# TensorE filler matmuls: a sweep over moving-operand addresses in the post-norm wait and after the last feed-forward

A Trainium2 kernel in raw Bass, reviewed for correctness before it was run.

## The reference

~~~python
import math
import jax
import jax.numpy as jnp
from jax import lax
import numpy as np
D_MODEL = 2048
BATCH = 1
SEQ = 256
DEPTH = 2
N_META = 16
CHUNK = 64
Q_BLOCK = 128
NORM_EPS = 1e-6
A_HEADS = 8
A_HEAD_DIM = 128
A_Q_RANK = 512
A_KV_RANK = 256
IDX_HEADS = 16
IDX_DIM = 64
TOPK_MAX = 256
TOPK_FRAC = 4
B_HEADS = 8
B_HEAD_DIM = 128
CONV_K = 4
C_HEADS = 8
C_QK_DIM = 256
C_V_DIM = 512
ROT_BASE = 10000.0
D_FF = -(-8 * D_MODEL // (3 * 256)) * 256
A_WIDTH = A_HEADS * A_HEAD_DIM
B_WIDTH = B_HEADS * B_HEAD_DIM
HY_IN_SIZES = (A_Q_RANK, A_KV_RANK, IDX_DIM, IDX_HEADS, 3 * B_WIDTH, B_WIDTH, B_HEADS, B_HEADS)
HY_IN_COLS = sum(HY_IN_SIZES)
C_QK_WIDTH = C_HEADS * C_QK_DIM
C_V_WIDTH = C_HEADS * C_V_DIM
RET_IN_SIZES = (C_QK_WIDTH, C_QK_WIDTH, C_V_WIDTH, C_V_WIDTH)
RET_IN_COLS = sum(RET_IN_SIZES)
N_EVEN = (DEPTH + 1) // 2
N_ODD = DEPTH // 2
kernel_name = 'hybrid_dsa_gdn_retention_trunk'
def _split(x, sizes):
    out, start = [], 0
    for s in sizes:
        out.append(x[..., start:start + s])
        start += s
    return out
def _rms(x):
    xf = x.astype(jnp.float32)
    return xf * lax.rsqrt(jnp.mean(xf * xf, axis=-1, keepdims=True) + NORM_EPS)
def rmsnorm(x, gain):
    return (_rms(x) * gain.astype(jnp.float32)).astype(x.dtype)
def l2norm(x):
    xf = x.astype(jnp.float32)
    return (xf * lax.rsqrt(jnp.sum(xf * xf, axis=-1, keepdims=True) + NORM_EPS)).astype(x.dtype)
def _to_chunks(a):
    front = (-N_META) % CHUNK
    a = jnp.pad(a, [(0, 0), (front, 0)] + [(0, 0)] * (a.ndim - 2))
    b, tp = a.shape[:2]
    a = a.reshape((b, tp // CHUNK, CHUNK) + a.shape[2:])
    return jnp.moveaxis(a, 3, 1)
def _from_chunks(a, t):
    b, h, n, c, d = a.shape
    a = a.reshape(b, h, n * c, d)[:, :, n * c - t:]
    return jnp.moveaxis(a, 1, 2)
def _causal_conv(x, w):
    c = x.shape[-1]
    return lax.conv_general_dilated(
        x, w.reshape(CONV_K, 1, c).astype(x.dtype), window_strides=(1,),
        padding=[(CONV_K - 1, 0)], dimension_numbers=('NWC', 'WIO', 'NWC'),
        feature_group_count=c)
def _rotate_pairs(x, pos):
    d = x.shape[-1]
    inv = 1.0 / (ROT_BASE ** jnp.linspace(0.0, 1.0, d // 2, dtype=jnp.float32))
    ang = pos.astype(jnp.float32)[:, None] * inv[None, :]
    cos, sin = jnp.cos(ang)[:, None, :], jnp.sin(ang)[:, None, :]
    x1 = x[..., 0::2].astype(jnp.float32)
    x2 = x[..., 1::2].astype(jnp.float32)
    y = jnp.stack([x1 * cos - x2 * sin, x1 * sin + x2 * cos], axis=-1)
    return y.reshape(x.shape).astype(x.dtype)
def dsa_attention(c_q, c_kv, k_idx_raw, w_idx_raw, q_norm, w_uq, w_qidx, kv_norm, w_ukv,
                  kidx_norm, n_ctx):
    b, t, _ = c_q.shape
    cq = rmsnorm(c_q, q_norm)
    q = (cq @ w_uq).reshape(b, t, A_HEADS, A_HEAD_DIM)
    q_idx = (cq @ w_qidx).reshape(b, t, IDX_HEADS, IDX_DIM)
    kv = (rmsnorm(c_kv, kv_norm) @ w_ukv).reshape(b, t, A_HEADS, 2 * A_HEAD_DIM)
    k, v = kv[..., :A_HEAD_DIM], kv[..., A_HEAD_DIM:]
    k_idx = rmsnorm(k_idx_raw, kidx_norm).astype(jnp.float32)
    w_idx = w_idx_raw.astype(jnp.float32) * (IDX_HEADS * IDX_DIM) ** -0.5
    top_k = min(TOPK_MAX, n_ctx // TOPK_FRAC)
    scale = A_HEAD_DIM ** -0.5
    n_blk = -(-t // Q_BLOCK)
    pad = n_blk * Q_BLOCK - t
    key_pos = jnp.arange(t)
    def blocks(a):
        a = jnp.pad(a, [(0, 0), (0, pad)] + [(0, 0)] * (a.ndim - 2))
        return jnp.moveaxis(a.reshape((b, n_blk, Q_BLOCK) + a.shape[2:]), 1, 0)
    def one_block(args):
        blk, q_b, qi_b, wi_b = args
        q_pos = blk * Q_BLOCK + jnp.arange(Q_BLOCK)
        causal = key_pos[None, :] <= q_pos[:, None]
        dots = jax.nn.relu(jnp.einsum('bqhd,bsd->bqhs', qi_b.astype(jnp.float32), k_idx))
        score = jnp.einsum('bqh,bqhs->bqs', wi_b, dots)
        score = jnp.where(causal[None], score, -jnp.inf)
        _, sel = lax.top_k(score, top_k)
        valid = sel <= q_pos[None, :, None]
        k_sel = jax.vmap(lambda kk, ii: kk[ii])(k, sel)
        v_sel = jax.vmap(lambda vv, ii: vv[ii])(v, sel)
        logits = jnp.einsum('bqhd,bqkhd->bqhk', q_b, k_sel).astype(jnp.float32) * scale
        logits = jnp.where(valid[:, :, None, :], logits, -jnp.inf)
        p = jax.nn.softmax(logits, axis=-1).astype(v.dtype)
        return jnp.einsum('bqhk,bqkhd->bqhd', p, v_sel)
    out = lax.map(one_block, (jnp.arange(n_blk), blocks(q), blocks(q_idx), blocks(w_idx)))
    out = jnp.moveaxis(out, 0, 1).reshape(b, n_blk * Q_BLOCK, A_WIDTH)
    return out[:, :t]
def _chunk_gated_delta(q, k, v, beta, g):
    f32 = jnp.float32
    t = q.shape[1]
    qc, kc, vc = (_to_chunks(a.astype(f32)) for a in (q, k, v))
    bc = _to_chunks(beta[..., None])[..., 0]
    gcum = jnp.cumsum(_to_chunks(g[..., None])[..., 0], axis=-1)
    lower = jnp.tril(jnp.ones((CHUNK, CHUNK), bool))
    strict = jnp.tril(jnp.ones((CHUNK, CHUNK), bool), -1)
    decay = jnp.exp(jnp.where(lower, gcum[..., :, None] - gcum[..., None, :], -jnp.inf))
    kb = kc * bc[..., None]
    a_mat = jnp.where(strict, jnp.einsum('bhnid,bhnjd->bhnij', kb, kc) * decay, 0.0)
    eye = jnp.eye(CHUNK, dtype=f32)
    t_mat = lax.linalg.triangular_solve(eye + a_mat, jnp.broadcast_to(eye, a_mat.shape),
                                        left_side=True, lower=True, unit_diagonal=True)
    u = t_mat @ (vc * bc[..., None])
    w = t_mat @ (kb * jnp.exp(gcum)[..., None])
    qk = jnp.einsum('bhnid,bhnjd->bhnij', qc, kc) * decay
    qg = qc * jnp.exp(gcum)[..., None]
    kd = kc * jnp.exp(gcum[..., -1:] - gcum)[..., None]
    g_last = jnp.exp(gcum[..., -1])
    def step(state, xs):
        u_i, w_i, qg_i, qk_i, kd_i, gl_i = xs
        v_new = u_i - w_i @ state
        o_i = qg_i @ state + qk_i @ v_new
        state = state * gl_i[..., None, None] + jnp.swapaxes(kd_i, -1, -2) @ v_new
        return state, o_i
    b, h = qc.shape[:2]
    state0 = jnp.zeros((b, h, B_HEAD_DIM, B_HEAD_DIM), f32)
    xs = tuple(jnp.moveaxis(a, 2, 0) for a in (u, w, qg, qk, kd, g_last))
    _, o = lax.scan(step, state0, xs)
    return _from_chunks(jnp.moveaxis(o, 0, 2), t)
def gated_deltanet(qkv, z, beta_raw, a_raw, conv_w, a_log, dt_bias, o_norm):
    b, t, _ = qkv.shape
    f32 = jnp.float32
    qkv = jax.nn.silu(_causal_conv(qkv, conv_w))
    q, k, v = _split(qkv, (B_WIDTH, B_WIDTH, B_WIDTH))
    shp = (b, t, B_HEADS, B_HEAD_DIM)
    q = l2norm(q.reshape(shp)) * B_HEAD_DIM ** -0.5
    k = l2norm(k.reshape(shp))
    v = v.reshape(shp)
    beta = jax.nn.sigmoid(beta_raw.astype(f32))
    g = -jnp.exp(a_log.astype(f32)) * jax.nn.softplus(a_raw.astype(f32) + dt_bias.astype(f32))
    o = _chunk_gated_delta(q, k, v, beta, g)
    o = rmsnorm(o, o_norm) * jax.nn.silu(z.reshape(shp).astype(f32))
    return o.reshape(b, t, B_WIDTH).astype(qkv.dtype)
def _chunk_retention(q, k, v):
    f32 = jnp.float32
    t = q.shape[1]
    qc, kc, vc = (_to_chunks(a.astype(f32)) for a in (q, k, v))
    log_gamma = jnp.log(1.0 - 2.0 ** (-5.0 - jnp.arange(C_HEADS, dtype=f32)))
    pos = jnp.arange(CHUNK, dtype=f32)
    rel = pos[:, None] - pos[None, :]
    dmask = jnp.where(rel >= 0, jnp.exp(jnp.maximum(rel, 0.0)[None] * log_gamma[:, None, None]), 0.0)
    scores = jnp.einsum('bhnid,bhnjd->bhnij', qc, kc) * dmask[None, :, None]
    o_intra = scores @ vc
    q_decay = jnp.exp((pos + 1.0)[None, :] * log_gamma[:, None])
    k_decay = jnp.exp((CHUNK - 1.0 - pos)[None, :] * log_gamma[:, None])
    chunk_decay = jnp.exp(CHUNK * log_gamma)
    qd = qc * q_decay[None, :, None, :, None]
    kd = kc * k_decay[None, :, None, :, None]
    def step(r, xs):
        qd_i, kd_i, v_i = xs
        o_i = qd_i @ r
        r = r * chunk_decay[None, :, None, None] + jnp.swapaxes(kd_i, -1, -2) @ v_i
        return r, o_i
    b, h = qc.shape[:2]
    r0 = jnp.zeros((b, h, C_QK_DIM, C_V_DIM), f32)
    _, o_inter = lax.scan(step, r0, tuple(jnp.moveaxis(a, 2, 0) for a in (qd, kd, vc)))
    return _from_chunks(o_intra + jnp.moveaxis(o_inter, 0, 2), t)
def hybrid_mixer(h, w_in, q_norm, w_uq, w_qidx, kv_norm, w_ukv, kidx_norm,
                 conv_w, a_log, dt_bias, o_norm, w_out, n_ctx):
    c_q, c_kv, k_idx, w_idx, qkv, z, beta_raw, a_raw = _split(h @ w_in, HY_IN_SIZES)
    o_a = dsa_attention(c_q, c_kv, k_idx, w_idx, q_norm, w_uq, w_qidx, kv_norm, w_ukv,
                        kidx_norm, n_ctx)
    o_b = gated_deltanet(qkv, z, beta_raw, a_raw, conv_w, a_log, dt_bias, o_norm)
    return jnp.concatenate([o_a, o_b], axis=-1) @ w_out
def retention_mixer(h, w_in, w_out):
    b, t, _ = h.shape
    q, k, v, gate = _split(h @ w_in, RET_IN_SIZES)
    pos = jnp.arange(t)
    q = _rotate_pairs(q.reshape(b, t, C_HEADS, C_QK_DIM), pos)
    k = _rotate_pairs(k.reshape(b, t, C_HEADS, C_QK_DIM), pos) * C_QK_DIM ** -0.5
    o = _chunk_retention(q, k, v.reshape(b, t, C_HEADS, C_V_DIM))
    o = _rms(o).astype(h.dtype).reshape(b, t, C_V_WIDTH)
    return (jax.nn.silu(gate) * o) @ w_out
def swiglu(h, w_gate, w_up, w_down):
    return (jax.nn.silu(h @ w_gate) * (h @ w_up)) @ w_down
def setup_inputs(seed: int = 0) -> dict:
    key = jax.random.key(seed)
    keys = iter(jax.random.split(key, 32))
    f32 = jnp.float32
    def normal(shape, scale):
        return jax.random.normal(next(keys), shape, f32) * scale
    def gain(shape):
        return 1.0 + normal(shape, 0.02)
    ne, no = N_EVEN, N_ODD
    a_log = jnp.log(jax.random.uniform(next(keys), (ne, B_HEADS), f32, 1.0, 16.0))
    dt = jnp.exp(jax.random.uniform(next(keys), (ne, B_HEADS), f32,
                                    math.log(1e-3), math.log(1e-1)))
    return {
        'x': normal((BATCH, SEQ, D_MODEL), 1.0),
        'meta_tokens': normal((N_META, D_MODEL), 1.0),
        'mix_norm_pre': gain((DEPTH, D_MODEL)),
        'mix_norm_post': gain((DEPTH, D_MODEL)),
        'ffn_norm_pre': gain((DEPTH, D_MODEL)),
        'ffn_norm_post': gain((DEPTH, D_MODEL)),
        'hy_w_in': normal((ne, D_MODEL, HY_IN_COLS), D_MODEL ** -0.5),
        'dsa_q_norm': gain((ne, A_Q_RANK)),
        'dsa_w_uq': normal((ne, A_Q_RANK, A_WIDTH), A_Q_RANK ** -0.5),
        'dsa_w_qidx': normal((ne, A_Q_RANK, IDX_HEADS * IDX_DIM), A_Q_RANK ** -0.5),
        'dsa_kv_norm': gain((ne, A_KV_RANK)),
        'dsa_w_ukv': normal((ne, A_KV_RANK, 2 * A_WIDTH), A_KV_RANK ** -0.5),
        'dsa_kidx_norm': gain((ne, IDX_DIM)),
        'gdn_conv_w': normal((ne, CONV_K, 3 * B_WIDTH), CONV_K ** -0.5),
        'gdn_a_log': a_log,
        'gdn_dt_bias': dt + jnp.log(-jnp.expm1(-dt)),
        'gdn_o_norm': gain((ne, B_HEAD_DIM)),
        'hy_w_out': normal((ne, A_WIDTH + B_WIDTH, D_MODEL), (A_WIDTH + B_WIDTH) ** -0.5),
        'ret_w_in': normal((no, D_MODEL, RET_IN_COLS), D_MODEL ** -0.5),
        'ret_w_out': normal((no, C_V_WIDTH, D_MODEL), C_V_WIDTH ** -0.5),
        'ffn_w_gate': normal((DEPTH, D_MODEL, D_FF), D_MODEL ** -0.5),
        'ffn_w_up': normal((DEPTH, D_MODEL, D_FF), D_MODEL ** -0.5),
        'ffn_w_down': normal((DEPTH, D_FF, D_MODEL), D_FF ** -0.5),
    }
def reference(x, meta_tokens, mix_norm_pre, mix_norm_post, ffn_norm_pre, ffn_norm_post,
              hy_w_in, dsa_q_norm, dsa_w_uq, dsa_w_qidx, dsa_kv_norm, dsa_w_ukv, dsa_kidx_norm,
              gdn_conv_w, gdn_a_log, gdn_dt_bias, gdn_o_norm, hy_w_out,
              ret_w_in, ret_w_out, ffn_w_gate, ffn_w_up, ffn_w_down):
    b, seq, _ = x.shape
    meta = jnp.broadcast_to(meta_tokens[None].astype(x.dtype), (b, N_META, D_MODEL))
    h = jnp.concatenate([meta, x], axis=1)
    for layer in range(DEPTH):
        i = layer // 2
        u = rmsnorm(h, mix_norm_pre[layer])
        if layer % 2 == 0:
            u = hybrid_mixer(u, hy_w_in[i], dsa_q_norm[i], dsa_w_uq[i], dsa_w_qidx[i],
                             dsa_kv_norm[i], dsa_w_ukv[i], dsa_kidx_norm[i], gdn_conv_w[i],
                             gdn_a_log[i], gdn_dt_bias[i], gdn_o_norm[i], hy_w_out[i], seq)
        else:
            u = retention_mixer(u, ret_w_in[i], ret_w_out[i])
        h = h + rmsnorm(u, mix_norm_post[layer])
        u = swiglu(rmsnorm(h, ffn_norm_pre[layer]), ffn_w_gate[layer], ffn_w_up[layer],
                   ffn_w_down[layer])
        h = h + rmsnorm(u, ffn_norm_post[layer])
    return h[:, N_META:]
_drawn_inputs = setup_inputs
def setup_inputs(seed=0):
    import zlib
    import numpy as np
    out = dict(_drawn_inputs(seed))
    spreads = {}
    factors = {'ffn_norm_post': 2.968, 'dsa_kv_norm': 4.69, 'gdn_o_norm': 8.0}
    for name, (base, spread) in spreads.items():
        noise = np.random.default_rng([zlib.crc32(name.encode()), seed]).standard_normal(out[name].shape)
        drawn = base * np.exp(spread * noise) if base else spread * noise
        out[name] = jnp.asarray(drawn.astype(out[name].dtype))
    for name, factor in factors.items():
        out[name] = (out[name] * factor).astype(out[name].dtype)
    return out
~~~

## The kernel before

This version passed the check below.

Parts that the change does not touch are left out, as marked.

~~~python
from contextlib import ExitStack
import numpy as np
import concourse.bass as bass
from concourse import mybir
F32 = mybir.dt.float32
F32R = mybir.dt.float32r
ACT = mybir.ActivationFunctionType
ALU = mybir.AluOpType
AX = mybir.AxisListType
P = 128
D = 2048
META = 16
SEQ = 256
T = META + SEQ
KC = D // P
DFF = 5632
HEADS = 8
EPS = 1e-6
BLK = [(0, 128), (128, 128), (256, 16)]
ROW = [(0, 128), (128, 256), (384, 272)]
ROWS_W = 656
TOPK = 64
IDX_HEADS = 16
IDX_DIM = 64
CH = 91
NCH = 3
LP = CH * NCH
LEVELS = 7
WHOLE = 5
HALF = DFF // P // 2
SUB = HALF // 2
QB = [(0, 91), (91, 91), (182, 90)]
QROW = [(0, 91), (91, 182), (273, 272)]
KROW = [(0, 0, 272), (272, 91, 181), (453, 182, 90)]
RROW = [(0, 0, 256), (256, 112, 144)]
R_TAIL = T - 32
REL_W = 400 + 4 * 16
MASKED = -1.0e30
NONCAUSAL = -3.0e38
TAKEN = -3.4e38
TAKEN_EDGE = -3.3e38
def stage_table():
    table, at = {}, [0, 0, 0]
    for name, *sizes in (
            ("latent", 8, 16, 8), ("mixer", 6 * HEADS + 18, 11 * HEADS + 40, 6 * HEADS + 24),
# ... lines 46 to 50 left out
            ("up3", 2 * HALF, 4 * HALF, 2 * HALF), ("down3", HALF, 2 * HALF, 8), ("end", 0, 0, 0)):
        table[name] = tuple(at)
        at = [x + y for x, y in zip(at, sizes)]
    return table
def added_after(norm, q, op):
    return 12 * (norm // 2 - 1) + 3 * q + op + 1
THIRD = ("up0", "ret_in", "up2")
# ... lines 58 to 60 left out
LAG = 3
INDEX_Q = (12, 24, 12)
# ... lines 63 to 67 left out
N_DOTS = FULL1 + IDX_HEADS
INDEX_AT = {(1, 0): (0, 1)}
# ... lines 70 to 73 left out
TOP_AT = {(1, 9 + m): [(0, m)] for m in range(TOPK // 8 - 1)}
# ... lines 75 to 83 left out
EARLY_K = [0, 1, 2, 3, 4, 8, 9, 10, 11, 12, 13, 14]
LATE_K = [5, 6, 7, 15]
EARLY_W = len(EARLY_K) * P
# ... lines 87 to 103 left out
LAST_AT, SLOT_FREE = last_table()
# ... lines 105 to 109 left out
def trunk(nc, a, out):
    ctx = ExitStack()
    st = stage_table()
    with ctx:
        def sb(name, shape, dt=F32, c=ctx):
            return c.enter_context(nc.sbuf_tensor(name, shape, dt))
        def sem(name):
            return ctx.enter_context(nc.semaphore(name))
# ... lines 118 to 124 left out
        sb("w_front", [P, 8])
        w_hi = sb("w_hi", [P, 2, 16 * P], F32R)
        sb("w_between", [P, 32])
        w_lo = sb("w_lo", [P, 2, 16 * P], F32R)
        sb("w_rear", [P, 40])
        with ExitStack() as turned:
# ... lines 131 to 150 left out
        with ExitStack() as first:
# ... lines 152 to 171 left out
            pick = sb("pick", [P, HEADS], F32, first)
            cols = sb("cols", [CH, 4, NCH, HEADS], F32, first)
            conv_in = sb("conv_in", [P, 3, 3 + T], F32, first)
            conv_acc = sb("conv_acc", [P, 3, T], F32, first)
# ... lines 176 to 190 left out
        with ExitStack() as second:
            with ExitStack() as whole:
                mid = sb("mid", [P, 64 * SEQ], F32R, whole)
            sb("mid_front", [P, 56 * SEQ], F32R, second)
            fourth_raw = sb("fourth_raw", [P, 8 * SEQ], F32, second)
            ffn_g = sb("ffn_g", [P, 2, T], F32, second)
            ffn_m = sb("ffn_m", [P, 2, T], F32, second)
# ... lines 198 to 202 left out
            with ExitStack() as late:
                gain_row = sb("gain_row", [P, D], F32, late)
            q_rot = sb("q_rot", [P, 2, SEQ], F32, second)
            k_rot = sb("k_rot", [P, 2, T], F32, second)
            k_tail = sb("k_tail", [P, 2, P], F32, second)
            rot_a = sb("rot_a", [P, 2, T], F32, second)
            ret_sq = sb("ret_sq", [P, 4, SEQ], F32, second)
            ret_r = sb("ret_r", [P, SEQ], F32, second)
        mid_hi = mid[:, 0:32 * SEQ]
        mid_lo = mid[:, 32 * SEQ:64 * SEQ]
        def mid_at(layer, low, j):
            if layer == 0:
                return 640 * j + (288 if low else 0)
            return (32 * SEQ + 32 if low else 64) + j * SEQ
        X_FRONT = 56
        def x_of(x, t0):
            if t0 == 0:
                return x[:, :, 0:T]
            return x[:, :, :].rearrange("p c t -> p (c t)")[:, X_FRONT:X_FRONT + KC * SEQ].rearrange(
                "p (c t) -> p c t", c=KC)
        u_rows = flat[:, 0:2 * D].rearrange("p (b d) -> p b d", b=2)
# ... lines 224 to 234 left out
        c2 = [0]
        at = carve(c2, [CH, NCH, CH])
        at_l = carve(c2, [CH, NCH, CH])
        qk = carve(c2, [CH, NCH, CH])
# ... lines 239 to 260 left out
        v_t = carve(c4, [P, T])
        ret_g = carve(c4, [P, 4, SEQ])
        ps = ctx.enter_context(nc.psum_tensor("ps", [P, 8, 512], F32))
        BK_SUM, BK_D0, BK_D1, BK_0, BK_1, BK_2, BK_3 = 2, 2, 3, 4, 5, 6, 7
        h_in = [sem(f"h_in{i}") for i in range(4)]
        gains_in = sem("gains_in")
# ... lines 267 to 302 left out
        LA = Steps(sem("lat_act"), "squared rooted hi_q hi_kv beta_exp exp a_exp ln decayed")
        LP_ = Steps(sem("lat_pe"), "summed index_w columns")
        LV = Steps(sem("lat_dve"), "pairs recip norm_q norm_kv lo shifted dt max abs one packed softplus nea decay "
# ... lines 306 to 310 left out
        TV = Steps(sem("top_dve"), " ".join(f"m{i} r{i}" for i in range(TOPK // 8)) + " chosen")
# ... lines 312 to 315 left out
        CV = Steps(sem("conv_dve"), "t00 t01 t02 t03 t10 t11 t12 t13 t20 t21 t22 t23")
        CA = Steps(sem("conv_act"), "silu0 silu1 silu2 gate")
        DP = Steps(sem("dsa_pe"), "logits vturned turned attended")
        DV = Steps(sem("dsa_dve"), "scored maxed recips y_lo")
        DA = Steps(sem("dsa_act"), "vt exped probs values turned y_hi")
        GP = Steps(sem("gdn_pe"), "spread scores turned tm0 "
                   + " ".join(f"y{i} z{i} t{i}" for i in range(1, WHOLE))
                   + " y5 z5 zt5 y6 zt6 w v0 k0 v1 k1 v2 o2")
        GA = Steps(sem("gdn_act"), "ln rnorm decayed decmat tm0 "
                   + " ".join(f"y{i} tt{i}" for i in range(1, WHOLE)) + " y5 y6 w vn0 vn1 vn2")
        GV = Steps(sem("gdn_dve"), "select kq kb arg masked mats at0 tt0 rows "
# ... lines 327 to 331 left out
        GG = Steps(sem("gdn_pool"), " ".join(f"lev{i}" for i in range(1, LEVELS) if i != WHOLE))
        FP = Steps(sem("gate_pe"), "osum")
        FA = Steps(sem("gate_act"), "o ln rnorm y_hi")
        FV = Steps(sem("gate_dve"), "om0 om1 y_lo")
        RP = Steps(sem("ret_pe"), "vt0 vt1 vt2 vt3 scores o osum")
        RV = Steps(sem("ret_dve"), "s s2 recip gr y y_lo")
        RA = Steps(sem("ret_act"), "dmask vr0 vr1 k_tail vr2 vr3 g0 g1 osq g2 rooted g3 y_hi")
        RG = Steps(sem("ret_pool"), "q k pair sum")
# ... lines 340 to 350 left out
        ROWS_END = {5: 0, 10: 1, 16: 2, 21: 3}
# ... lines 352 to 355 left out
        FFN_W = SUB * P
        FULL = 16 * P
        HALF_W = 8 * P
# ... lines 359 to 466 left out
        CONSTS1 = 2 * 16
        FROM = [0, 0, 0, 0, 0, META, META, META]
        def token_blocks(norm):
            return [(0, P), (T - P, P), (P, T - 2 * P)] if FROM[norm] == 0 else [(META, P), (T - P, P)]
        def square_slot(norm, k):
            part = [ffn_g, ffn_m, k_rot, rot_a][k // 2 % 4] if norm else [sq, conv_acc][k // 2 % 2]
            return part[:, k % 2, FROM[norm]:T]
        @block.tensor
        def _(pe):
            def mm(o, lhs, rhs, start, stop):
                return nc.tensor.matmul(o, lhs, rhs, start=start, stop=stop)
            def multiply(o, slot, w0, n, xh, xl, start=True, stop=True, before=None, behind=None, piece=None,
                         ahead=None):
                for k in range(n):
                    if piece is not None and w0 + k == 8:
                        pe.wait_ge(lo_ready, 2 * piece + 2)
                    wh = w_hi[:, slot, (w0 + k) * P:(w0 + k + 1) * P]
                    wl = w_lo[:, slot, (w0 + k) * P:(w0 + k + 1) * P]
                    if before:
                        before(k)
                    mm(o, wh, xh(k), start and k == 0, False)
                    mm(o, wh, xl(k), False, False)
                    if ahead and k == n - 1:
                        ahead()
                    last = mm(o, wl, xh(k), False, stop and k == n - 1)
                    if piece is not None and w0 + k == 7:
                        last.then_inc(products, 1)
                    if behind:
                        behind(k)
                return last
            def open_tile(piece, tile):
                pe.wait_ge(lo_ready, 2 * piece + 1)
                if not (isinstance(tile, int) and tile < 2):
                    pe.wait_ge(drained, tile - 1)
            def sum_of(norm, k):
                t0 = FROM[norm]
                pe.wait_ge(squared, KC * norm + k + 1)
                first = isinstance(k, int) and k == 0
                if first and norm:
                    pe.wait_ge(r_ready, norm)
                mm(ps[:, BK_SUM, t0:T], ones[:], square_slot(norm, k), first,
                   isinstance(k, int) and k == KC - 1).then_inc(summed, 1)
            def keep_warm(n):
                for _ in range(n):
                    mm(ps[:, BK_2, 0:P], ones[:], ident[:], True, True)
            def sum_all(norm, t0):
                pe.wait_ge(summed, KC * norm + KC - 2)
                pe.wait_ge(r_ready, norm)
                for b, (c, _) in enumerate(token_blocks(norm)):
                    mm(ps[:, BK_SUM + b, 0:1], sq_sum[:, c:c + P], ones[:, 0:1], True, False)
                pe.wait_ge(squared, KC * norm + KC - 1)
                for b, (c, _) in enumerate(token_blocks(norm)):
                    mm(ps[:, BK_SUM + b, 0:1], sq[:, 0, c:c + P], ones[:, 0:1], False, False)
                keep_warm(1)
                pe.wait_ge(squared, KC * norm + KC)
                for b, (c, _) in enumerate(token_blocks(norm)):
                    last = mm(ps[:, BK_SUM + b, 0:1], sq[:, 1, c:c + P], ones[:, 0:1], False, True)
                last.then_inc(summed, 2)
                keep_warm(3)
                pe.wait_ge(r_ready, norm + 1)
                for b, (c, n) in enumerate(token_blocks(norm)):
                    last = mm(ps[:, BK_3, c:c + n], r_col[0:n, b:b + 1].to_broadcast([n, P]), ident[0:n, 0:n],
                              True, True)
                last.then_inc(spread, 1)
                if norm < 7:
                    keep_warm(9)
            def fresh_hi(norm, k, t0):
                o = ps[:, BK_0, t0:T]
                pe.wait_ge(x_hi_ready, KC * (norm // 2) + k + 1)
                mm(o, w_hi[:, 0, k * P:(k + 1) * P], x_of(x_hi, t0)[:, k], k == 0, False)
                mm(o, w_lo[:, 0, k * P:(k + 1) * P], x_of(x_hi, t0)[:, k], False, False)
            def fresh_lo(norm, k, t0):
                pe.wait_ge(x_lo_ready, KC * (norm // 2) + k + 1)
                return mm(ps[:, BK_0, t0:T], w_hi[:, 0, k * P:(k + 1) * P], x_of(x_lo, t0)[:, k],
                          False, k == KC - 1)
            def fresh_pair(base):
                behind, t0 = 10, FROM[0]
                pe.wait_ge(lo_ready, 2 * base + 1)
                for k in range(KC + behind):
                    j = k - behind
                    if j == 0:
                        pe.wait_ge(lo_ready, 2 * (base + 1) + 1)
                    if k == 8:
                        pe.wait_ge(lo_ready, 2 * base + 2)
                    if j == 8:
                        pe.wait_ge(lo_ready, 2 * (base + 1) + 2)
                    if k < KC:
                        fresh_hi(0, k, t0)
                        half = fresh_lo(0, k, t0)
                        if k in (7, KC - 1):
                            half.then_inc(products, 1)
                        sum_of(0, k)
                    if j >= 0:
                        last = multiply(ps[:, BK_1, t0:T], 1, j, 1, lambda _: x_hi[:, j, t0:T],
                                        lambda _: x_lo[:, j, t0:T], j == 0, j == KC - 1)
                last.then_inc(products, 2)
            def fresh_three(stage, norm, t0):
                base = st[stage][0]
                pe.wait_ge(lo_ready, 2 * base + 1)
                for k in range(KC + 2):
                    j, n = k - 1, k - 2
                    if k < KC:
                        if k == 8:
                            pe.wait_ge(lo_ready, 2 * base + 2)
                        fresh_hi(norm, k, t0)
                    if 0 <= j < KC:
                        if j % 8 == 0:
                            pe.wait_ge(lo_ready, 2 * (base + 1) + 1 + j // 8)
                        pair = multiply(ps[:, BK_1, t0:T], 1, j, 1, lambda _: x_of(x_hi, t0)[:, j],
                                        lambda _: x_of(x_lo, t0)[:, j], j == 0, j == KC - 1)
                        if j == 7:
# ... lines 578 to 580 left out
                    if n >= 0:
                        if n == 0:
                            pe.wait_ge(third_lo_ready, 2 * THIRD.index(stage) + 2)
                        cut, o = slice(n * P, (n + 1) * P), ps[:, BK_2, t0:T]
                        mm(o, third_hi[:, cut], x_of(x_hi, t0)[:, n], n == 0, False)
                        mm(o, third_hi[:, cut], x_of(x_lo, t0)[:, n], False, False)
# ... lines 587 to 655 left out
            for _ in range(24):
                mm(ps[:, BK_2, 0:P], conv_acc[:, 2, 0:P], conv_acc[:, 2, 0:P], True, True)
            pe.wait_ge(ones_in, 16)
            from_x("latent", 4, norm=0)
# ... lines 660 to 761 left out
            def gdn_spread(i, f):
                pe.wait_ge(GV.sem, GV.after("select", i))
                mm(ps[:, BK_2, 0:LP + 1], ones_two[:], gsel_two[:, 0, :], True, True)
                mm(ps[:, BK_3, 0:LP + 1], ones_two[:], gsel_two[:, 1, :], True, True).then_inc(GP.sem, 1)
            def gdn_scores(i):
# ... lines 767 to 772 left out
            def gdn_turn(i):
# ... lines 774 to 776 left out
                for n in range(NCH):
                    nc.tensor.transpose(ps[0:CH, BK_2, n * P:(n + 1) * P], kq[:, 0, c(n)], ident[:])
                for n in range(NCH):
                    last = nc.tensor.transpose(ps[0:CH, BK_3, n * P:(n + 1) * P], qkv[:, 2, c(n)], ident[:])
# ... lines 781 to 799 left out
            def gdn_t(i, l):
# ... lines 801 to 803 left out
                for n in range(NCH):
                    last = nc.tensor.transpose(ps[0:CH, BK_2, c(n)], tm[:, n], ident[0:CH, 0:CH])
                last.then_inc(GP.sem, 1)
            def gdn_y(i, l, ready=True):
# ... lines 808 to 811 left out
                for n in range(NCH):
# ... lines 813 to 816 left out
                    else:
                        z, m = 1 << l, min(1 << l, CH - (1 << l))
                        last = mm(ps[0:m, BK_1, n * z:n * z + z], at[0:z, n, z:z + m], tm[0:z, n, 0:z], True, True)
                last.then_inc(GP.sem, 1)
            def gdn_z(i, l, ready=True):
                if ready:
                    gdn_z_ready(i, l)
                if l >= WHOLE:
                    z, m = 1 << l, min(1 << l, CH - (1 << l))
                    low = slice(z, z + m)
                    if l > WHOLE:
                        for n in range(NCH):
                            last = mm(ps[0:CH, BK_2, n * m:n * m + m], ym[:, n], tt[:, n, low], True, True)
                        last.then_inc(GP.sem, 1)
                        return
# ... lines 832 to 834 left out
                    for n in range(NCH):
                        last = mm(ps[0:z, BK_2, n * m:n * m + m], ym[low, n, 0:z], tt[low, n, low], True, True)
                    last.then_inc(GP.sem, 1)
                    return
# ... lines 839 to 855 left out
            def gdn_o(i, n):
# ... lines 857 to 859 left out
                if n < NCH - 1:
                    mm(ps[:, BK_2, 0:P], kd[:, n], v_new[:, n], True, True).then_inc(GP.sem, 1)
                last = mm(ps[:, BK_0, c(n)], v_new[:, n], qk[:, n], n == 0, True)
                if n == NCH - 1:
# ... lines 864 to 987 left out
            def columns():
                pe.wait_ge(LV.sem, LV.after("scan2"))
                for w in range(2):
                    for n in range(NCH):
                        c0 = (w * NCH + n) * HEADS
                        last = nc.tensor.transpose(ps[0:CH, BK_2, c0:c0 + HEADS], gb8[:, w, n * CH:(n + 1) * CH],
                                                   ident[0:HEADS, 0:HEADS])
                last.then_inc(LP_.sem, 1)
# ... lines 996 to 1100 left out
            def down_rows(n):
                base, _, tile0 = st[f"down{n}"]
                def unit(q, b):
# ... lines 1104 to 1107 left out
                    o = ps[:, rows_bank(d, b), 0:512]
                    mm(o, mid[:, at_hi:at_hi + P], w_hi[:, q // 4 % 2, cut], k == 0, False)
                    mm(o, mid[:, at_lo:at_lo + P], w_hi[:, q // 4 % 2, cut], False, False)
                    return mm(o, mid[:, at_hi:at_hi + P], w_lo[:, q // 4 % 2, cut], False, k == HALF - 1)
                def part(v, b):
                    d = v // 11
# ... lines 1114 to 1134 left out
            def ffn(layer, norm):
                t0 = FROM[norm]
                w = T - t0
                for half in range(2):
# ... lines 1139 to 1143 left out
                    out_proj(f"down{n}", 2, SUB, FFN_W,
                             lambda k: mid[:, mid_at(0, False, k):mid_at(0, False, k) + w],
                             lambda k: mid[:, mid_at(0, True, k):mid_at(0, True, k) + w], t0,
                             norm + 1 if half else None,
                             lambda k: pe.wait_ge(mid_lo_ready, HALF * n + k + 1))
# ... lines 1149 to 1167 left out
            def ret_round(i, norm=None):
# ... lines 1169 to 1172 left out
                    ret_tile(i, s, META if s < 2 else 0)
                ret_tile(i, 4)
                ret_tile(i, 5)
                turn_v(i, 0)
                ret_tile(i, 6)
                turn_v(i, 1)
                ret_tile(i, 7)
                turn_v(i, 2)
                ret_tile(i, 8, META)
                turn_v(i, 3)
                pe.wait_ge(RG.sem, RG.after("k", i))
                pe.wait_ge(RA.sem, RA.after("k_tail", i))
                for kb, (c0, q0, nq) in enumerate(RROW):
                    k0, nk = BLK[kb]
                    for c in range(2):
                        mm(ps[0:nk, BK_D0, c0:c0 + nq], k_rot[:, c, k0:k0 + nk], q_rot[:, c, q0:q0 + nq],
                           c == 0, c == 1)
                for c in range(2):
                    last = mm(ps[:, BK_D0, 400:416], k_tail[:, c], q_rot[:, c, SEQ - 16:SEQ], c == 0, c == 1)
                last.then_inc(RP.sem, 1)
                ret_tile(i, 9, META)
                pe.wait_ge(RV.sem, RV.after("s2", i))
                pe.wait_ge(RA.sem, RA.after("vr3", i))
                for b in range(2):
                    o = ps[:, BK_0 + b, :].rearrange("p (j t) -> p j t", j=2)
                    for j in range(2):
                        for kb, (c0, q0, nq) in enumerate(RROW):
                            mm(o[:, j, q0:q0 + nq], v_rows[:, kb, (2 * b + j) * P:(2 * b + j + 1) * P],
                               ret_s[:, c0:c0 + nq], j == 0 and kb == 0, False)
                    tail = ret_s[:, 400 + 32 * b:432 + 32 * b].rearrange("p (j t) -> p j t", j=2)
                    last = mm(o[:, :, SEQ - 16:SEQ], v_tail_rows, tail, False, True)
                last.then_inc(RP.sem, 1)
                ret_tile(i, 10, META)
                pe.wait_ge(RG.sem, RG.after("sum", i))
                mm(ps[:, BK_2, 0:SEQ], ones[:], ret_sq[:, 0], True, True).then_inc(RP.sem, 1)
                ret_tile(i, 11, META)
            ret_round(0, 4)
            with pe.Fori(1, HEADS) as i:
                ret_round(i)
            def ready_ret(k):
                if k == 4 * (HEADS - 1):
                    pe.wait_ge(RV.sem, RV.after("y_lo", HEADS - 1))
            out_proj("ret_out", 2, KC, FULL, lambda k: mid_hi[:, k * SEQ:(k + 1) * SEQ],
                     lambda k: mid_lo[:, k * SEQ:(k + 1) * SEQ], META, 5, ready_ret)
            ffn(1, 6)
        @block.scalar
        def _(act):
            def split_hi(nth, width, piece, signals, step=1, parts=(0, 1)):
                if 0 in parts:
                    act.wait_ge(piece_in[piece % 2], 16 * nth)
                for b, (cut, count) in enumerate(halves(width)):
                    if b not in parts:
                        continue
                    if signals is not None:
                        act.wait_ge(products, signals + step * b)
                    nc.scalar.activation(w_hi[:, piece % 2, cut], raw[:, piece % 2, cut],
                                         ACT.Copy).then_inc(hi_ready, count)
            def split_next(stage, i, q, per_round, width, parts=(0, 1)):
                base, sig, _ = st[stage]
                missing = thirds_upto(stage) - (stage in THIRD and isinstance(i, int) and i == 0 and q <= 0)
                split_hi(base // 2 + per_round // 2 * i + (q + 1) // 2 + 1 - missing, width, q + 1,
                         sig + 2 * per_round * i + 2 * q - 1, parts=parts)
            def split_third(stage, b):
                if b == 0:
                    act.wait_ge(third_in, 16 * (THIRD.index(stage) + 1))
                cut = slice(b * HALF_W, (b + 1) * HALF_W)
                nc.scalar.activation(third_hi[:, cut], third_raw[:, cut], ACT.Copy).then_inc(third_hi_ready, 1)
            def split_opening(stage, part):
                base, sig, _ = st[stage]
                if part is None:
                    act.wait_ge(piece_in[0], 16 * (base // 2 + 3 - thirds_upto(stage)))
                    act.wait_ge(products, sig + 4)
                    for cut, count in halves(FULL):
                        nc.scalar.activation(w_hi[:, 0, cut], raw[:, 0, cut], ACT.Copy).then_inc(hi_ready, count)
                    return
                if part == 0:
                    act.wait_ge(fourth_in, 16 * (THIRD.index(stage) + 1))
                act.wait_ge(products, sig + (1, 4)[part])
                cut, count = halves(FULL)[part]
                nc.scalar.activation(w_hi[:, 1, cut], fourth_raw[:, cut], ACT.Copy
                                     ).then_inc(hi_ready, count + (2 if part == 0 else 0))
            def apart():
                act.wait_ge(cleared, 1)
            def square(norm, k, slot, src, src_ready, ready_at):
                t0 = FROM[norm]
                act.wait_ge(src_ready, ready_at)
                n = KC * norm + k
                if not (isinstance(n, int) and n < 2):
                    act.wait_ge(summed, n - 1)
                apart()
                nc.scalar.activation(sq[:, slot, t0:T], src[:, ds1(k), t0:T], ACT.Square).then_inc(squared, 1)
# ... lines 1264 to 1343 left out
            def split_head(i, s, parts=(0, 1)):
                piece, sig, _, loads = head_at(i)
                w = 4 * P if s == 4 and not (isinstance(i, int) and i < LAG - 1) else FULL
                for p in parts:
# ... lines 1348 to 1354 left out
                    else:
                        act.wait_ge(products, sig + 2 * s - 3 + p)
                    nc.scalar.activation(w_hi[:, s % 2, cut], raw[:, s % 2, cut], ACT.Copy).then_inc(hi_ready, count)
            def split_dsa(i, s, width, parts=(0, 1)):
                piece, sig, _, loads = dsa_at(i)
# ... lines 1360 to 1466 left out
            def gdn_square(i):
                act.wait_ge(CA.sem, CA.after("silu1", i))
                to = kq[:, 2:4, 0:T] if isinstance(i, int) and i == 0 else qk_sq
                nc.scalar.activation(to, qkv[:, 0:2, 0:T], ACT.Square).then_inc(gdn_squared, 1)
            def gdn_ln(i):
                act.wait_ge(gdn_summed, i + 1)
# ... lines 1473 to 1478 left out
            def gdn_decayed(i):
                act.wait_ge(GP.sem, GP.after("spread", i))
                nc.scalar.activation(dec[:], ps[:, BK_2, 0:LP], ACT.Exp).then_inc(GA.sem, 1)
            def gdn_decmat(i):
                act.wait_ge(GV.sem, GV.after("arg", i))
# ... lines 1484 to 1489 left out
            def gdn_y(i, l):
                if 1 < l <= WHOLE:
                    act.wait_ge(GP.sem, GP.after(f"t{l - 1}", i))
                    nc.scalar.activation(tt.rearrange("p n t -> p (n t)"), ps[0:CH, BK_2, 0:LP], ACT.Copy
                                         ).then_inc(GA.sem, 1)
                act.wait_ge(GP.sem, GP.after(f"y{l}", i))
# ... lines 1496 to 1527 left out
            def mixer_body(i, g, f, d):
# ... lines 1529 to 1534 left out
                if d is not None:
                    piece, sig, _, loads = dsa_at(d)
                    act.wait_ge(piece_in[0], 16 * (loads + 2))
                    act.wait_ge(products, sig + 1)
                    nc.scalar.activation(w_hi[:, 0, 0:4 * P], raw[:, 0, 0:4 * P], ACT.Copy).then_inc(quarter_hi, 1)
                    nc.scalar.activation(w_hi[:, 0, 4 * P:8 * P], raw[:, 0, 4 * P:8 * P], ACT.Copy
                                         ).then_inc(hi_ready, 1)
                gdn_ln(g)
# ... lines 1543 to 1549 left out
                if first:
                    act.wait_ge(LV.sem, LV.after("cols01"))
                    nc.scalar.activation(cols[:, 2], cols[:, 0], ACT.Exp).then_inc(LA.sem, 1)
                if f is not None:
                    out_rnorm(f)
# ... lines 1555 to 1613 left out
            def split_last(name, width, parts=(0, 1), second=0):
                piece = LAST_AT[name][0] + second
                for p in parts:
# ... lines 1617 to 1621 left out
                    act.wait_ge(products, SLOT_FREE[piece - 2][p])
                    nc.scalar.activation(w_hi[:, piece % 2, cut], raw[:, piece % 2, cut], ACT.Copy
                                         ).then_inc(hi_ready, count)
            def split_mix8(behind):
# ... lines 1626 to 1628 left out
                act.wait_ge(products, LAST_AT["mix6"][1] + 2 if behind else SLOT_FREE[piece - 2][1])
                nc.scalar.activation(w_hi[:, piece % 2, cut], raw[:, piece % 2, cut], ACT.Copy).then_inc(hi_ready, 1)
            g = HEADS - 1
            split_dsa(5, 1, 4 * P)
# ... lines 1633 to 1742 left out
            def ffn(layer, norm):
                w = T - FROM[norm]
                for half in range(2):
# ... lines 1746 to 1748 left out
                    def mid_hi_of(j, slot):
                        act.wait_ge(mid_ready, HALF * n + j + 1)
                        apart()
                        nc.scalar.activation(mid[:, bass.ds(mid_at(layer, False, j), w)], ffn_m[:, slot, 0:w], ACT.Copy
                                             ).then_inc(mid_hi_ready, 1)
                    def body(i, last):
# ... lines 1755 to 1779 left out
            def ret_y(i):
                act.wait_ge(RV.sem, RV.after("y", i))
                apart()
                nc.scalar.activation(mid_hi[:, bass.ds(i * 4 * SEQ, 4 * SEQ)],
                                     ret_sq[:].rearrange("p j t -> p (j t)"), ACT.Copy).then_inc(RA.sem, 1)
            def ret_round(i, last):
# ... lines 1786 to 1795 left out
                for s in range(12):
# ... lines 1797 to 1825 left out
                    if s == 11:
                        silu_g(2)
                        act.wait_ge(RP.sem, RP.after("osum", i))
                        nc.scalar.activation(ret_r[:], ps[:, BK_2, 0:SEQ], ACT.Sqrt, scale=1.0 / (4 * P),
                                             bias=eps_col[:, 0:1]).then_inc(RA.sem, 1)
                        silu_g(3)
# ... lines 1832 to 1839 left out
        def _(dve):
            V = nc.vector
            def split_lo(slot, width, piece, start=0, end=2):
                for b, (cut, count) in enumerate(halves(width)):
                    if start <= b < end:
                        dve.wait_ge(hi_ready, 2 * piece + b + 1)
                        V.tensor_tensor(w_lo[:, slot, cut], raw[:, slot, cut], w_hi[:, slot, cut],
                                        ALU.subtract).then_inc(lo_ready, count)
            def split_third(stage, b):
# ... lines 1849 to 1865 left out
            def fill_x(norm, piece=None):
# ... lines 1867 to 1875 left out
                else:
# ... lines 1877 to 1895 left out
                    for b, (cut, count) in enumerate(halves(FULL)):
                        dve.wait_ge(hi_ready, 2 * (piece + 2) + b + 1)
                        V.tensor_tensor(w_lo[:, 1, cut], fourth_raw[:, cut], w_hi[:, 1, cut], ALU.subtract
                                        ).then_inc(lo_ready, count + (2 if b == 0 else 0))
                    split_lo(0, FULL, piece + 3, 0, 1)
# ... lines 1901 to 1954 left out
            def split_lo_part(i, s, parts):
                piece = head_at(i)[0]
                w = 4 * P if s == 4 and not (isinstance(i, int) and i < LAG - 1) else FULL
                for p in parts:
# ... lines 1959 to 1964 left out
                    cut = slice(p * w // 4, (p + 1) * w // 4)
                    done = V.tensor_tensor(w_lo[:, s % 2, cut], raw[:, s % 2, cut], w_hi[:, s % 2, cut],
                                           ALU.subtract)
                    if p % 2:
# ... lines 1969 to 2154 left out
            def gdn_arg(i):
                for n in range(NCH):
                    V.tensor_scalar(at_l[:, n], ps[0:CH, BK_2, n * CH:(n + 1) * CH], cols[:, 0, n, ds1(i)], 0.0,
                                    ALU.subtract, ALU.min)
                V.tensor_tensor(kd_last[:].unsqueeze(2), bank(BK_2)[:, :, CH - 1:CH], cols[:, 0, :, ds1(i)],
# ... lines 2160 to 2168 left out
            def gdn_rows(i):
                dve.wait_ge(GP.sem, GP.after("turned", i))
                V.tensor_tensor(kbg, rows(BK_2), over(cols[:, 3, :, ds1(i)], P), ALU.mult)
                V.tensor_tensor(kd, rows(BK_2), over(kd_last[:].unsqueeze(2), P), ALU.mult)
                V.tensor_tensor(vb, rows(BK_3), over(cols[:, 1, :, ds1(i)], P), ALU.mult).then_inc(GV.sem, 1)
            def gdn_tt0(i):
                dve.wait_ge(GV.sem, GV.after("mats", i))
                V.tensor_tensor(at_l, at, each(levels[:, 0]), ALU.mult).then_inc(GV.sem, 1)
                dve.wait_ge(GV.sem, GV.after("at0", i))
                V.tensor_tensor(tt, each(ident[0:CH, 0:CH]), at_l, ALU.subtract).then_inc(GV.sem, 1)
# ... lines 2179 to 2193 left out
            def gdn_state(i, n):
                dve.wait_ge(GP.sem, GP.after(f"k{n}", i))
                if n == 0:
                    V.tensor_copy(state[:], ps[:, BK_2, 0:P]).then_inc(GV.sem, 1)
                else:
                    V.scalar_tensor_tensor(state[:], state[:], dec[:, (n + 1) * CH - 1:(n + 1) * CH],
                                           ps[:, BK_2, 0:P], ALU.mult, ALU.add).then_inc(GV.sem, 1)
            def out_gate(i):
                dve.wait_ge(FA.sem, FA.after("rnorm", i))
# ... lines 2203 to 2210 left out
            def mixer_body(i, g, f, d):
# ... lines 2212 to 2223 left out
                if first:
                    gdn_select(g)
                    dve.wait_ge(LP_.sem, LP_.after("columns"))
                    V.tensor_copy(cols[:, 0:2].rearrange("p a n t -> p (a n t)"),
                                  ps[0:CH, BK_2, 0:2 * NCH * HEADS]).then_inc(LV.sem, 1)
                    dve.wait_ge(LV.sem, LV.after("cols01"))
                gdn_kq(g)
# ... lines 2231 to 2240 left out
                if first:
                    dve.wait_ge(LA.sem, LA.after("decayed"))
                    V.tensor_tensor(cols[:, 3], cols[:, 1], cols[:, 2], ALU.mult).then_inc(LV.sem, 1)
                    dve.wait_ge(LV.sem, LV.after("cols3"))
                gdn_rows(g)
# ... lines 2246 to 2450 left out
            def ffn(layer, norm):
                t0 = FROM[norm]
                w = T - t0
                for half in range(2):
# ... lines 2455 to 2458 left out
                    def body(i, last):
                        for s in range(2):
# ... lines 2461 to 2483 left out
                            V.tensor_tensor(mid[:, bass.ds(mid_at(layer, True, j), w)], ffn_m[:, s, 0:w],
                                            mid[:, bass.ds(mid_at(layer, False, j), w)], ALU.subtract).then_inc(mid_lo_ready, 1)
                    rounds(dve, HALF // 2, body, peeled=2 * (1 - half))
                    if layer:
# ... lines 2488 to 2500 left out
            def ret_finish(i):
# ... lines 2502 to 2513 left out
                V.tensor_tensor(mid_lo[:, bass.ds(i * 4 * SEQ, 4 * SEQ)], ret_sq[:].rearrange("p j t -> p (j t)"),
                                mid_hi[:, bass.ds(i * 4 * SEQ, 4 * SEQ)], ALU.subtract).then_inc(RV.sem, 1)
            def ret_round(i):
                first = isinstance(i, int) and i == 0
# ... lines 2518 to 2568 left out
        def _(pool):
            G = nc.gpsimd
# ... lines 2571 to 2631 left out
            for to, part in ((bias_q[1][0:37, 0:P], bias[91:P, 0:P]),
                             (bias_q[1][37:91, :], bias[0:54, P:P + 182]),
                             (bias_q[2][0:74, 0:2 * P], bias[54:P, P:3 * P]),
                             (bias_q[2][74:90, :], bias[0:16, 3 * P:ROWS_W])):
                pool.dma_start(to, part).then_inc(bias_moved, 16)
            with pool.Fori(2, HEADS) as i:
                for l in range(1, WHOLE):
# ... lines 2639 to 2655 left out
            def square_fours(norm):
                t0 = FROM[norm]
                def add(q, to, other):
                    G.tensor_tensor(square_slot(norm, 4 * q + to), square_slot(norm, 4 * q + to),
                                    square_slot(norm, 4 * q + other), ALU.add).then_inc(added, 1)
# ... lines 2661 to 2696 left out
def kernel(**inputs):
# ... lines 2698 to 2735 left out
    arrays["gain_row"] = np.tile(norms[7], (P, 1))
# ... lines 2737 to 2755 left out
    arrays["log_gamma"] = np.tile(log_gamma.astype(np.float32), (P, 1))
# ... lines 2757 to 2766 left out
    aps = {k: nc.dram_tensor(f"in_{k}", v.shape, mybir.dt.from_np(v.dtype), kind="ExternalInput").ap()
           for k, v in arrays.items()}
    out = nc.dram_tensor("out_t", (2, P, D), F32, kind="ExternalOutput").ap()
# ... lines 2770 to 2774 left out
~~~

## The change

The change replaces the nine small `keep_warm` matmuls at the end of `sum_all` with sixteen float32r matmuls. Their moving operand starts at chosen byte offsets modulo 1024 inside `mid`, and their stationary operand sits at a fixed offset chosen per norm. A second sweep after the last feed-forward pairs `w_hi` and `w_lo` columns with the same kind of placed moving operand. All products go to PSUM columns that nothing reads, so the array stays busy, the effect of operand placement can be seen, and the trunk's arithmetic is unchanged.

~~~diff
--- before.py
+++ after.py
@@ -508,8 +508,11 @@
                    isinstance(k, int) and k == KC - 1).then_inc(summed, 1)
             def keep_warm(n):
                 for _ in range(n):
                     mm(ps[:, BK_2, 0:P], ones[:], ident[:], True, True)
+            def stream(to, cols, wt, place):
+                at = (place - 352) % 1024 // 4
+                mm(ps[:, to, 0:cols], wt, mid[:, at:at + cols], True, True)
             def sum_all(norm, t0):
                 pe.wait_ge(summed, KC * norm + KC - 2)
                 pe.wait_ge(r_ready, norm)
                 for b, (c, _) in enumerate(token_blocks(norm)):
@@ -528,9 +531,12 @@
                     last = mm(ps[:, BK_3, c:c + n], r_col[0:n, b:b + 1].to_broadcast([n, P]), ident[0:n, 0:n],
                               True, True)
                 last.then_inc(spread, 1)
                 if norm < 7:
-                    keep_warm(9)
+                    at = (({1: 160, 3: 672, 5: 288}[norm] - 352) % 1024 + 8192) // 4
+                    for n in range(8):
+                        for _ in range(2):
+                            stream(BK_2, SEQ, mid[:, at:at + P], 32 * n)
             def fresh_hi(norm, k, t0):
                 o = ps[:, BK_0, t0:T]
                 pe.wait_ge(x_hi_ready, KC * (norm // 2) + k + 1)
                 mm(o, w_hi[:, 0, k * P:(k + 1) * P], x_of(x_hi, t0)[:, k], k == 0, False)
@@ -1214,8 +1220,12 @@
                     pe.wait_ge(RV.sem, RV.after("y_lo", HEADS - 1))
             out_proj("ret_out", 2, KC, FULL, lambda k: mid_hi[:, k * SEQ:(k + 1) * SEQ],
                      lambda k: mid_lo[:, k * SEQ:(k + 1) * SEQ], META, 5, ready_ret)
             ffn(1, 6)
+            for wt, place in ([(w_hi[:, 0, 0:P], 32 * n) for n in range(16)] + [(w_lo[:, 0, 0:P], 32 * n) for n in range(8)]
+                              + [(w_hi[:, 0, P:2 * P], 32 * n) for n in range(8)]):
+                for _ in range(2):
+                    stream(0, T, wt, place)
         @block.scalar
         def _(act):
             def split_hi(nth, width, piece, signals, step=1, parts=(0, 1)):
                 if 0 in parts:
~~~

## The check

The check is the build for the chip, then a run in the instruction-level simulator with its race detector on. The run must end, and the outputs must be finite and agree with the reference within bounds. The ways it can end:

A. it passes
B. a data race: two accesses to the same memory (SBUF, PSUM or DRAM) that nothing orders, a PSUM bank conflict among them
C. a semaphore race: a wait that different increments can meet, or an increment or clear that is not ordered with a wait and can change what the wait sees
D. deadlock or hang: instructions wait on each other for ever, whether the build finds the cycle, the simulator stops, or the run times out
E. NaN or inf turns up in an output or on the way
F. wrong values: finite, but they differ from the reference by more than the check allows
G. a read of memory that was never written or still holds another tile's data, or an access out of bounds
H. the build refuses the kernel: no space, an operand or instruction that the hardware rules do not allow, or a check of the builder such as low-precision accumulation
I. the chip stops the program with an error

## The review, before the run

**Addresses.** `at = (place - 352) % 1024 // 4`. In `sum_all`, places 0..224 give `at` 168..224, so the moving reads cover `mid[:, 168:480]`. The stationary slices start at 2256 (norm 1), 2128 (norm 3) and 2288 (norm 5). In the final sweep `at` is 168..248 and 0..32, so reads end at 520. All lie inside the 16384 columns and far below the `fourth_raw` overlay in the last 2048. The dict has keys 1, 3 and 5. The visible callers pass post-norms, and norm 7 is cut off by `if norm < 7`.

**Names and operand rules.** `at` is local to `stream` and to `sum_all`, so `gdn_y` still sees the carved `at`. Both operands of each matmul are F32R, M is 128 and N is 256 or 272. Each output fits one bank.

**Semaphores.** No wait or increment is added. `last.then_inc(spread, 1)` still comes before the filler, so no new deadlock or semaphore race follows.

**PSUM in `sum_all`.** The filler widens bank 6 from columns 0:128 to 0:256. The same function already writes that bank with `keep_warm(1)` and `keep_warm(3)`. The sum columns are in banks 2 to 4 and the spread is in bank 7. The next user of bank 6 in `fresh_three` is TensorE itself, opening with `n == 0` as start.

**`mid` at norms 3 and 5.** At norm 3, TensorE has passed `pe.wait_ge(mid_lo_ready, HALF * n + k + 1)`, so the ACT and DVE writes are ordered before the reads. The layer-0 layout leaves gaps at 272:288 and 2192:2208, which hold whatever was there before. At norm 5, `ret_y` and `ret_finish` filled whole rows contiguously. Later writers (`ret_y`, then `mid_hi_of` behind `mid_ready`) depend on TensorE work that follows the filler in program order.

**`mid` at norm 1: least trust.** No instruction has written `mid` under that name yet. Its bytes overlay the `first` tensors. Reads hit bytes 672–1920 and 9024–9536 of each partition on all 128 partitions. If a 91-partition tensor or an unused pad lies there, the simulator's NaN fill reaches bank 6. If a top-k score row lies there, values near -3.4e38 could overflow. The listing hides those allocations. In favour: the visible 91-partition GDN matrices are carved from a separate `flat`, and most visible tensors are full height. Ordering looks sound, because TensorE has waited for `squared` and `r_ready`, after all mixer work. Nothing reads the garbage, since bank 6 is overwritten with a start flag.

**PSUM bank 0 at the end.** The final sweep writes `ps[:, 0, 0:T]` with no wait after `ffn(1, 6)`. The last output rows accumulate in `rows_bank(d, b)`, whose definition is not shown. If bank 0 held `d = 3`, the drain would race with the sweep. Two token blocks are open at once, so double buffering over `d` needs at least four banks. A natural mapping then puts `d = 3` in banks 2/3 or 6/7. An earlier `d` in bank 0 ends at piece 5 or 16 by `ROWS_END`. Its drain would then be ordered by the `lo_ready` waits for pieces up to 21, provided the draining engine reads it before its later splits. The PSUM page of the Trainium skill makes same-bank overlap of two engines an error, so this is the second doubt.

**Weights at the end.** Slot 0 of `w_hi` and `w_lo` holds piece 20 of `down3`, already awaited. No later piece overwrites it.

**Numerics.** No consumed value changes.

Chances: A 0.58, B 0.13, C 0.01, D 0.01, E 0.11, F 0.02, G 0.11, H 0.02, I 0.01.

Forecast: A

## The result

The version read memory that it had not written, or went out of bounds.

~~~text
RuntimeError: Attempt to read data for sbuf tensor mid (id: 72) accessed memory that's potentially conflicting with
  - y_hi (line 115, 
~~~

## The repair

A later version passed the same check. Against the failing version:

~~~diff
--- before.py
+++ after.py
@@ -503,21 +503,20 @@
                 pe.wait_ge(squared, KC * norm + k + 1)
                 first = isinstance(k, int) and k == 0
                 if first and norm:
                     pe.wait_ge(r_ready, norm)
                 mm(ps[:, BK_SUM, t0:T], ones[:], square_slot(norm, k), first,
                    isinstance(k, int) and k == KC - 1).then_inc(summed, 1)
             def keep_warm(n):
                 for _ in range(n):
                     mm(ps[:, BK_2, 0:P], ones[:], ident[:], True, True)
-            def stream(to, cols, wt, place):
-                at = (place - 352) % 1024 // 4
-                mm(ps[:, to, 0:cols], wt, mid[:, at:at + cols], True, True)
+            def stream(to, cols, wt, rows, at):
+                mm(ps[:, to, 0:cols], wt, rows[:, at:at + cols], True, True)
             def sum_all(norm, t0):
                 pe.wait_ge(summed, KC * norm + KC - 2)
                 pe.wait_ge(r_ready, norm)
                 for b, (c, _) in enumerate(token_blocks(norm)):
                     mm(ps[:, BK_SUM + b, 0:1], sq_sum[:, c:c + P], ones[:, 0:1], True, False)
                 pe.wait_ge(squared, KC * norm + KC - 1)
                 for b, (c, _) in enumerate(token_blocks(norm)):
                     mm(ps[:, BK_SUM + b, 0:1], sq[:, 0, c:c + P], ones[:, 0:1], False, False)
                 keep_warm(1)
@@ -525,23 +524,28 @@
                 for b, (c, _) in enumerate(token_blocks(norm)):
                     last = mm(ps[:, BK_SUM + b, 0:1], sq[:, 1, c:c + P], ones[:, 0:1], False, True)
                 last.then_inc(summed, 2)
                 keep_warm(3)
                 pe.wait_ge(r_ready, norm + 1)
                 for b, (c, n) in enumerate(token_blocks(norm)):
                     last = mm(ps[:, BK_3, c:c + n], r_col[0:n, b:b + 1].to_broadcast([n, P]), ident[0:n, 0:n],
                               True, True)
                 last.then_inc(spread, 1)
-                if norm < 7:
-                    at = (({1: 160, 3: 672, 5: 288}[norm] - 352) % 1024 + 8192) // 4
+                rows = y_hi[:, :, :].rearrange("p c t -> p (c t)") if norm == 1 else mid[:, :]
+                if norm in (1, 5):
+                    at = ((160 if norm == 1 else 288) - 352) % 1024 // 4 + 2048
                     for n in range(8):
                         for _ in range(2):
-                            stream(BK_2, SEQ, mid[:, at:at + P], 32 * n)
+                            stream(BK_2, SEQ, rows[:, at:at + P], rows, (32 * n - 352) % 1024 // 4)
+                elif norm == 3:
+                    for at in (0, 8, 16, 288, 296, 304, 640, 928):
+                        for _ in range(2):
+                            stream(BK_2, SEQ, rows[:, 1280 + 80:1280 + 80 + P], rows, at)
             def fresh_hi(norm, k, t0):
                 o = ps[:, BK_0, t0:T]
                 pe.wait_ge(x_hi_ready, KC * (norm // 2) + k + 1)
                 mm(o, w_hi[:, 0, k * P:(k + 1) * P], x_of(x_hi, t0)[:, k], k == 0, False)
                 mm(o, w_lo[:, 0, k * P:(k + 1) * P], x_of(x_hi, t0)[:, k], False, False)
             def fresh_lo(norm, k, t0):
                 pe.wait_ge(x_lo_ready, KC * (norm // 2) + k + 1)
                 return mm(ps[:, BK_0, t0:T], w_hi[:, 0, k * P:(k + 1) * P], x_of(x_lo, t0)[:, k],
                           False, k == KC - 1)
@@ -1215,22 +1219,23 @@
             ret_round(0, 4)
             with pe.Fori(1, HEADS) as i:
                 ret_round(i)
             def ready_ret(k):
                 if k == 4 * (HEADS - 1):
                     pe.wait_ge(RV.sem, RV.after("y_lo", HEADS - 1))
             out_proj("ret_out", 2, KC, FULL, lambda k: mid_hi[:, k * SEQ:(k + 1) * SEQ],
                      lambda k: mid_lo[:, k * SEQ:(k + 1) * SEQ], META, 5, ready_ret)
             ffn(1, 6)
+            rows = mid[:, :]
             for wt, place in ([(w_hi[:, 0, 0:P], 32 * n) for n in range(16)] + [(w_lo[:, 0, 0:P], 32 * n) for n in range(8)]
                               + [(w_hi[:, 0, P:2 * P], 32 * n) for n in range(8)]):
                 for _ in range(2):
-                    stream(0, T, wt, place)
+                    stream(0, T, wt, rows, (place - 352) % 1024 // 4)
         @block.scalar
         def _(act):
             def split_hi(nth, width, piece, signals, step=1, parts=(0, 1)):
                 if 0 in parts:
                     act.wait_ge(piece_in[piece % 2], 16 * nth)
                 for b, (cut, count) in enumerate(halves(width)):
                     if b not in parts:
                         continue
                     if signals is not None:
~~~

## Which parts matter

Each of these was run through the same check:

- only the part of the repair at lines 1224 to 1224 (from `for wt, place in ([(w_hi[:, 0, 0:P], 32 * n) for n in range(16)] + [(w`) of the failing version: read memory that it had not written, or went out of bounds, as before

## Why

**The fault.** At norm 1, TensorE reads `mid` before any instruction in the printed code has written it. The line is `stream(BK_2, SEQ, mid[:, at:at + P], 32 * n)` in `sum_all`. Inside `stream`, the moving operand is also a slice of `mid`.

`mid` is allocated under `whole`, inside `second`, after the `first` scope has closed. It therefore reuses space that earlier tensors occupy. Norm 1 follows the layer-0 mixer and its output projection. The printed writers of `mid` are the feed-forward (`mid_hi_of` on ScalarE and its VectorE partner) and the retention steps, and all of them come later.

**The arithmetic.** For norm 1, `at` is ((160 - 352) % 1024 + 8192) // 4 = 2256, so the stationary read is `mid[:, 2256:2384]`. The eight places give moving starts 168 to 224, so the moving reads cover `mid[:, 168:480]`. The tool reports that a read for `mid` conflicts with `y_hi`, so some of the bytes read still belonged to `y_hi`. The simulator refuses such a read whatever the bytes contain and whatever becomes of the product. Its "line 115" is the `return` inside the helper `sb`, so the message as printed does not name the reading line. Norm 1 is the earliest of the new reads in program order.

**A second site of the same kind.** At norm 3, `mid` holds the layer-0 layout, `640 * j + (288 if low else 0)`, in rows 272 wide. Columns 272:288, 560:640 and 2192:2208 are gaps.
- The moving reads over 168:480 cross 272:288.
- The stationary read 2128:2256 crosses 2192:2208.

Unless a line left out writes those gaps, these reads also touch bytes never written as `mid`. That site was not run alone.

**What the repair does.**
- `rows = y_hi[:, :, :].rearrange("p c t -> p (c t)") if norm == 1 else mid[:, :]` makes norm 1 read through the tensor that owns the bytes and has been written. This line answers the message. The element offsets are the same as before, 2256 and 168 to 224.
- The `elif norm == 3` branch picks moving starts 0, 8, 16, 288, 296, 304, 640 and 928, and the stationary slice 1360:1488. With 256 columns each, every read stays inside one written row: 0:272, 288:560, 640:912, 928:1200 or 1280:1552. This removes the gap reads.
- Norm 5 keeps its addresses. Retention has filled `mid_hi` contiguously by then.
- The new signature of `stream` only carries the change. The final sweep reads the same columns as before. The one part run alone was the added line `rows = mid[:, :]` before that sweep, which changes no read by itself; it failed as before.

For norm 1 the repair makes the filler's input defined. Since the product is discarded, the kernel's results are not affected either way.

**Not settled.** The norm-1 and norm-3 edits were not run apart, so no run shows that norm 1 alone would have been enough. The allocation of `y_hi` is left out. It is therefore not shown whether `y_hi` and `mid` share a start address, or whether the repaired norm-1 reads keep the intended byte placement.

## On a chip

Probably only the checker objects: TensorE would multiply whatever bytes lie there into bank 6, and the next visible user of that bank, `fresh_three`, opens with `n == 0` as its start flag and overwrites them. This rests on the code and on the Trainium skill's PSUM page, by which a first matmul overwrites instead of adding; no chip run is shown.

## The review in hindsight

The review found the right place under "`mid` at norm 1: least trust" and stated the decisive fact: "No instruction has written `mid` under that name yet." It then weighed what the bytes might contain, a NaN fill or a score near -3.4e38, and whether the read was ordered, and gave G 0.11. It closed with "Nothing reads the garbage, since bank 6 is overwritten with a start flag."

That step leaned on a read being harmless when its product is discarded. The simulator judges the read itself and refuses bytes that still belong to an earlier tensor. The nesting of the `ExitStack` scopes together with the position of norm 1 before the first feed-forward was enough to make G the likeliest outcome without the hidden allocations, unless a line left out writes `mid` earlier.

The same slip occurs at norm 3. The review named the gaps 272:288 and 2192:2208, said they "hold whatever was there before", and went on.

The doubt about bank 0 in the final sweep was reasonable. The repaired version keeps that sweep at the same addresses and passed.

## What to carry to other kernels

When filler or warm-up instructions are given real tensors as operands, treat every operand as a true read: check that each byte was written through that tensor and that the write is ordered before this read, even if the result is thrown away. Where scopes reuse space, a tensor declared in a later scope should not be read until its own writers have run; read instead through a tensor that is live and already written there. Where a layout has padding between rows, work out each slice's first and last column against the rows actually written.
